# A change to a kernel

A Trainium2 kernel in Tile. Each change is traced through the code before it is run; then its result is given, and at the end why.

## The inputs

From the reference program:

~~~python
D_MODEL = 2048
BATCH = 1
SEQ = 256
DEPTH = 2
MOBA_WIDTH = D_MODEL // 2
MOBA_HEAD_DIM = 64
MOBA_HEADS = MOBA_WIDTH // MOBA_HEAD_DIM
MOBA_BLOCK = 256
MOBA_TOPK = 3
MOBA_Q_CHUNK = 16
ROPE_THETA = 500000.0
ROPE_DIM = MOBA_HEAD_DIM // 4
GMLP_WIDTH = D_MODEL - MOBA_WIDTH
GMLP_CHUNK = 128
GMLP_GROUP_DIM = 128
GMLP_GROUPS = GMLP_WIDTH // GMLP_GROUP_DIM
GMLP_LN_EPS = 1e-5
EVEN_IN_WIDTH = 3 * MOBA_WIDTH + 2 * GMLP_WIDTH
RWKV_HEAD_DIM = 64
RWKV_HEADS = D_MODEL // RWKV_HEAD_DIM
DECAY_LORA = 96
AAA_LORA = 96
MV_LORA = 64
GATE_LORA = 256
RWKV_GN_EPS = 64e-5
D_FF = ((8 * D_MODEL // 3 + 255) // 256) * 256
CONV_WIDTH = 3
NORM_EPS = 1e-6
N_EVEN = (DEPTH + 1) // 2
N_ODD = DEPTH // 2
N_VRES = max(N_ODD - 1, 0)
kernel_name = 'hybrid_moba_gmlp_rwkv7_convffn'
_first_inputs = setup_inputs
_narrow_inputs = setup_inputs
~~~

The reference program's inputs, by name, type and shape:

~~~text
x: float32 [1, 256, 2048]
mix_norm_g: float32 [2, 2048]
ffn_norm_g: float32 [2, 2048]
final_norm_g: float32 [2048]
even_w_in: float32 [1, 2048, 5120]
even_w_out: float32 [1, 2048, 2048]
sgu_ln_g: float32 [1, 1024]
sgu_ln_b: float32 [1, 1024]
sgu_w: float32 [1, 8, 128, 128]
sgu_b: float32 [1, 8, 128]
rwkv_mu: float32 [1, 6, 2048]
rwkv_w_rkv: float32 [1, 3, 2048, 2048]
rwkv_w_o: float32 [1, 2048, 2048]
rwkv_w0: float32 [1, 2048]
rwkv_w1: float32 [1, 2048, 96]
rwkv_w2: float32 [1, 96, 2048]
rwkv_a0: float32 [1, 2048]
rwkv_a1: float32 [1, 2048, 96]
rwkv_a2: float32 [1, 96, 2048]
rwkv_g1: float32 [1, 2048, 256]
rwkv_g2: float32 [1, 256, 2048]
rwkv_k_k: float32 [1, 2048]
rwkv_k_a: float32 [1, 2048]
rwkv_r_k: float32 [1, 2048]
rwkv_gn_g: float32 [1, 2048]
rwkv_gn_b: float32 [1, 2048]
rwkv_v0: float32 [0, 2048]
rwkv_v1: float32 [0, 2048, 64]
rwkv_v2: float32 [0, 64, 2048]
ffn_w_up: float32 [2, 2048, 11264]
ffn_conv_w: float32 [2, 3, 5632]
ffn_conv_b: float32 [2, 5632]
ffn_w_down: float32 [2, 5632, 2048]
~~~

## The kernel

This version passes the check below. Parts that the changes do not touch are left out, as marked.

~~~python
import math
from contextlib import ExitStack
import numpy as np
import concourse.bass as bass
import concourse.tile as tile
from concourse import bass_utils, bacc, mybir
from concourse._compat import with_exitstack
F32 = mybir.dt.float32
F32R = mybir.dt.float32r
AF = mybir.ActivationFunctionType
ALU = mybir.AluOpType
AX = mybir.AxisListType
PSUM = bass.MemoryType.PSUM
P = 128
D = 2048
S = 256
KT = D // P
DFF = 5632
FT = DFF // P
NEG = -1.0e30
VEC = {}
def _vec_layout():
    off = 0
    for name, n in (("mix0", 16), ("ffn0", 16), ("mix1", 16), ("ffn1", 16), ("fin", 16),
                    ("mu", 96), ("w0", 16), ("a0", 16), ("kk", 16), ("ka", 16), ("rk", 16),
                    ("gnb", 16), ("cw0", 132), ("cb0", 44), ("cw1", 132), ("cb1", 44)):
        VEC[name] = off
        off += n
    return off
NVEC = _vec_layout()
CST = {"ident": 0, "cos": 128, "sin": 384, "amask": 640, "tril": 1024}
NCST = 1024 + 128
LEVELS = (2, 4, 8, 16)
CSR = {"aq": 0, "m1": 256, "eye": 288, "lev": 320, "par": 384, "sel": 386, "rst": 388}
NCSR = 388 + 4 * 65
DEC = math.exp(-0.5) / 2
KO = 12
BANKS = {"pd": 2, "pa": 1, "sc": 3}
class Trunk:
    def __init__(self, ctx, tc, a):
        self.ctx, self.tc, self.nc, self.a = ctx, tc, tc.nc, a
        nc = self.nc
        self.const = ctx.enter_context(tc.tile_pool(name="const", bufs=1))
        self.xpool = ctx.enter_context(tc.tile_pool(name="xpool", bufs=1))
        self.wpool = ctx.enter_context(tc.tile_pool(name="wpool", bufs=1))
        self.spool = ctx.enter_context(tc.tile_pool(name="spool", bufs=1))
        self.ps = ctx.enter_context(tc.tile_pool(name="ps", bufs=1, space=PSUM))
        self.turn = 0
        self.x2 = [self.xpool.tile([P, 2, S], F32, name=f"x{k}") for k in range(KT // 2)]
        self.x = [self.x2[k // 2][:, k % 2] for k in range(KT)]
        self.vec = self.const.tile([P, NVEC], F32, name="vec")
        nc.sync.dma_start(self.vec[:, 0:16], a["vec"][:, 0:16])
        self.ident = self.const.tile([P, 128], F32, name="ident")
        self.mean_col = self.const.tile([P, 1], F32, name="mean_col")
        nc.gpsimd.memset(self.mean_col, 1.0 / D)
        warm = self.spool.tile([P, 1], F32, name="warm")
        nc.scalar.activation(warm, self.mean_col, AF.Gelu)
        self.mhalf = self.const.tile([P, 16], F32, name="mhalf")
        nc.gpsimd.memset(self.mhalf, -0.5)
    def bank(self, tag):
        return self.ps.tile([P, 512], F32, name=tag, bufs=BANKS[tag])
    def twin(self):
        return self.ps.tile([P, 2, 512], F32, name="pp")
    def dense_bank(self):
        self.turn += 1
        if self.turn % 4 < 2:
            return self.bank("pd")
        if self.turn % 4 == 2:
            self.two = self.twin()
        return self.two[:, self.turn % 2]
    def v(self, name, i=0, n=1):
        o = VEC[name] + i
        return self.vec[:, o:o + n]
    def load_w(self, src, n, np_=P):
        nc = self.nc
        raw = self.wpool.tile([P, 1024], F32, name="w_raw", bufs=4)
        if isinstance(src, list):
            n *= len(src)
            for i, s in enumerate(src):
                nc.sync.dma_start(raw[:np_, i * s.shape[-1]:(i + 1) * s.shape[-1]], s)
        else:
            nc.sync.dma_start(raw[:np_, :n], src)
        hi = self.wpool.tile([P, 1024], F32R, name="w_hi", bufs=3)
        lo = self.wpool.tile([P, 1024], F32R, name="w_lo", bufs=3)
        halves = [(slice(None, np_), slice(j, min(j + 512, n))) for j in range(0, n, 512)]
        for h in halves:
            nc.scalar.copy(hi[h], raw[h])
        for h in halves:
            nc.vector.tensor_sub(lo[h], raw[h], hi[h])
        return hi, lo
    def feed(self, blocks, pieces):
        nc = self.nc
        for src in blocks:
            n = src.shape[-1]
            raw = self.wpool.tile([P, 1024], F32, name="w_raw", bufs=4)
            nc.sync.dma_start(raw[:, :n], src)
            hi = self.wpool.tile([P, 1024], F32R, name="w_hi", bufs=3)
            lo = self.wpool.tile([P, 1024], F32R, name="w_lo", bufs=3)
            self.fed.append((hi, lo))
            for j in range(0, n, 512):
                e = min(j + 512, n)
                nc.scalar.copy(hi[:, j:e], raw[:, j:e])
                yield
            for j in range(0, n, pieces):
                nc.vector.tensor_sub(lo[:, j:j + pieces], raw[:, j:j + pieces], hi[:, j:j + pieces])
                yield
    def dense_f(self, xc, o, sub=2, n=None):
        nc = self.nc
        n = n or len(xc)
        for k in range(n):
            if k % 8 == 0:
                kn = min(8, n - k)
                self.fneed += (kn + 3) // 4
            if k % sub == 0:
                self.fneed += 1
                while self.fdone < self.fneed + AHEAD and next(self.feeder, self) is not self:
                    self.fdone += 1
                if k % 8 == 0:
                    hi, lo = self.fed.pop(0)
            j = k % 8 * P
            h, l = hi[:, j:j + P], lo[:, j:j + P]
            if k < n - 1:
                nc.tensor.matmul(o, h, xc[k], start=k == 0, stop=False)
            nc.tensor.matmul(o[:, 0:S], l, xc[k][:, 0:S], start=False, stop=False)
            if k == n - 1:
                nc.tensor.matmul(o, h, xc[k], start=False, stop=True)
            if (k + 1) % sub == 0:
                yield
    def dense_ag(self, src, xc, ps, mw=P, sub=None, n=None):
        nc = self.nc
        n = n or len(xc)
        w = mw * len(ps)
        step = 1024 // w
        load = lambda k0: self.load_w(src[:, k0 * w:min(k0 + step, n) * w], (min(k0 + step, n) - k0) * w)
        nxt = load(0)
        for k0 in range(0, n, step):
            kn = min(step, n - k0)
            hi, lo = nxt
            for k in range(k0, k0 + kn):
                if k == k0 + kn - 1 and k0 + kn < n:
                    nxt = load(k0 + kn)
                for i, o in enumerate(ps):
                    j = (k - k0) * w + i * mw
                    h, l = hi[:, j:j + mw], lo[:, j:j + mw]
                    xh, xl = xc[k][:, 0:S], xc[k][:, S:2 * S]
# ... lines 146 to 153 left out
                    if k == n - 1:
                        nc.tensor.matmul(o, h, xc[k], start=False, stop=True)
                if sub and (k + 1) % sub == 0:
                    yield
    def dense_a(self, src, xc, mw=P, ms=1, two=True):
        ps = [self.dense_bank()[:mw, 0:S * (1 + two)] for _ in range(ms)]
        for _ in self.dense_ag(src, xc, ps, mw):
            pass
        return ps
    def fold(self, out, o):
        t = self.spool.tile([P, S], F32, name="half", bufs=2)[:o.shape[0]]
        self.nc.scalar.copy(t, o[:, S:2 * S])
        self.nc.vector.tensor_add(out, o[:, 0:S], t)
    def accumulate(self, m, o):
        for h in range(0, o.shape[-1], S):
            self.nc.vector.tensor_add(self.x[m], o[:, h:h + S], self.x[m])
    def dense_bg(self, src, xc, ps, pre=lambda k: None, one=0):
        nc = self.nc
        n = KT
        def load(k0):
            pre(k0)
            cut = 1 if k0 < one else 2
            return [self.load_w(src[:, k * 512:(k + cut) * 512], 512 * cut) for k in range(k0, k0 + 2, cut)]
        nxt = load(0)
        for k0 in range(0, n, 2):
            cut = 1 if k0 < one else 2
            ws = nxt
            for k in (k0, k0 + 1):
                if k == k0 and k0 + 2 < n:
                    nxt = load(k0 + 2)
                j = (k - k0) % cut * 512
# ... lines 185 to 192 left out
    def dense_b(self, src, xc, pre=lambda k: None, one=0):
        ps = [self.dense_bank() for _ in range(2)]
        for _ in self.dense_bg(src, xc, ps, pre, one):
            pass
        return ps
    def norm_begin(self, g, pool, tag):
        self.ng = g
        self.nacc = None
        self.nxc = []
        self.npool, self.ntag = pool, tag
    def norm_square(self, k):
        nc = self.nc
        sq = self.spool.tile([P, S], F32, name="sq", bufs=2)
        nc.scalar.activation(sq, self.x[k], AF.Square)
        if k == KT - 1:
            self.nlast = sq
        elif k == 0:
            self.nacc = self.spool.tile([P, S], F32, name="sqacc")
            nc.gpsimd.tensor_scalar_add(self.nacc, sq, KT * 1e-6)
        else:
            nc.gpsimd.tensor_add(self.nacc, self.nacc, sq)
    def norm_gain(self, k):
        nc = self.nc
        x, g = self.x[k], self.v(self.ng, k)
        if self.ng == "fin":
            if k % 2 == 0:
                self.nxc.append(self.npool.tile([P, 2, S], F32, name=self.ntag))
            nc.scalar.activation(self.nxc[-1][:, k % 2], x, AF.Identity, scale=g)
        elif self.npool is not None:
            t = self.npool.tile([P, 2 * S], F32R, name=self.ntag)
# ... lines 223 to 226 left out
    def norm_feed(self, k):
        self.norm_square(k)
        self.norm_gain(k)
    def rsqrt_cols(self, out, src, eps):
        t = self.spool.tile([P, 16], F32, name="rs_tmp", bufs=2)
        n = out.shape[-1]
        self.nc.gpsimd.tensor_scalar_add(t[:, :n], src, eps)
        self.nc.gpsimd.tensor_tensor(out, t[:, :n], self.mhalf[:, :n], op=ALU.pow)
    def norm_end(self):
        nc = self.nc
# ... lines 237 to 241 left out
        self.rcol = self.spool.tile([P, 2], F32, name="rcol", bufs=2)
        ms = self.spool.tile([P, 2], F32, name="ms", bufs=2)
        nc.vector.tensor_copy(ms, ps[:, 0:2])
        nc.gpsimd.tensor_tensor(self.rcol, ms, self.mhalf[:, 0:2], op=ALU.pow)
        self.rb = self.spool.tile([P, S], F32, name="rb", bufs=1)
        pb = self.bank("pa")
# ... lines 248 to 253 left out
    def split(self, t, src):
        nc = self.nc
        hi, lo = t[:, 0:S], t[:, S:2 * S]
        if len(src.shape) == 3:
            hi, lo = (z.rearrange("p (c t) -> p c t", c=2) for z in (hi, lo))
        nc.scalar.copy(hi, src)
        nc.vector.tensor_sub(lo, src, hi)
    def residual(self, w, xc, ms=1):
        for m in range(0, KT, ms):
            for i, o in enumerate(self.dense_a(w[m // ms], xc, ms=ms, two=len(xc) >= KT and m < KT - 1)):
                self.accumulate(m + i, o)
                self.norm_feed(m + i)
    def first(self, k):
        self.nc.sync.dma_start(self.x2[k // 2], self.a["xT"][k // 2])
        for i in (k, k + 1):
            self.norm_gain(i)
    def even(self, xcp, ypool, ytag):
        nc, a = self.nc, self.a
        yc = [ypool.tile([P, 2 * S], F32R, name=ytag) for _ in range(KT)]
        with self.tc.tile_pool(name="even", bufs=1) as ev:
            self.norm_begin("mix0", xcp, "xc")
            xc = self.nxc
            ps0 = self.dense_b(a["w_evb"][0], xc, self.first, 2)
            for k in range(KT):
                self.norm_square(k)
            nc.sync.dma_start(self.ident, a["cst"][:, 0:128])
            lnb = ev.tile([P, 3, 1024], F32, name="lnb")
            c2 = ev.tile([P, NCST - 128], F32, name="cst2")
            wsT = ev.tile([P, 8, P], F32, name="wsT")
            cc = lambda n, w: c2[:, CST[n] - 128:CST[n] - 128 + w]
            def gains(b):
                cs = slice(512 * b, 512 * b + 512)
                nc.sync.dma_start(lnb[:, 0:2, cs], a["sgu_vec"][:, 0:2, cs].to_broadcast([P, 2, 512]))
            gains(0)
            def consts(k):
                if k == 6:
                    gains(1)
                elif k == 8:
                    nc.sync.dma_start(lnb[:, 2], a["sgu_vec"][:, 2].to_broadcast([P, 1024]))
                elif k == 10:
                    nc.sync.dma_start(wsT, a["sgu_wT"])
                elif k == 12:
                    nc.sync.dma_start(c2, a["cst"][:, 128:NCST])
                elif k == 14:
                    nc.sync.dma_start(self.vec[:, 16:NVEC], a["vec"][:, 16:NVEC])
            self.norm_end()
            vn = ev.tile([P, 2, 1024], F32, name="vn")
            for b in range(2):
                ps = ps0 if b == 0 else self.dense_b(a["w_evb"][b], xc, consts)
                for t in range(2):
                    gv = ev.tile([P, 4, P], F32, name="gv", bufs=2)
                    nc.scalar.activation(gv.rearrange("p a b -> p (a b)"), ps[t], AF.Gelu,
                                         scale=self.rcol[:, t:t + 1])
                    st = ev.tile([P, 4, 6], F32, name="st", bufs=2)
                    mv = ev.tile([P, 4, 2], F32, name="mv", bufs=2)
                    rs = ev.tile([P, 4], F32, name="rs", bufs=2)
# ... lines 310 to 320 left out
            wm = ev.tile([P, 8, P], F32, name="wm")
            nc.vector.tensor_mul(wm, wsT, cc("tril", P).unsqueeze(1).to_broadcast([P, 8, P]))
            for g in range(8):
                o, = self.dense_a(a["w_eva"][g], xc)
                u = ev.tile([P, S], F32, name="u", bufs=2)
                self.fold(u, o)
                nc.gpsimd.tensor_mul(u, u, self.rb)
                nc.scalar.activation(u, u, AF.Gelu)
                pm = self.bank("pa")
# ... lines 330 to 332 left out
                mx = ev.tile([P, 2, P], F32, name="mx", bufs=2)
                nc.vector.tensor_add(mx, pm[:, 0:S].rearrange("p (c t) -> p c t", c=2),
                                     lnb[:, 2, g * P:(g + 1) * P].unsqueeze(1).to_broadcast([P, 2, P]))
                nc.vector.tensor_mul(u, u, mx.rearrange("p c t -> p (c t)"))
                self.split(yc[8 + g], u)
            vt = ev.tile([P, 2, 1024], F32, name="vt")
            for b in range(2):
# ... lines 340 to 343 left out
            w = dict(vt=vt, xc=xc, cc=cc, qs=[ev.tile([P, S], F32, name=f"qs{i}") for i in range(2)])
            for n in ("cos", "sin"):
                w[n] = ev.tile([P, S], F32, name=n)
                nc.gpsimd.tensor_mul(w[n], cc(n, S), self.rb)
            for p in range(10):
                heads = self.heads_in(p, ev, w) if p < 8 else iter(())
                lead(heads, RL)
                weave((self.heads_values(p - 2, ev, w, yc), 3) if p >= 2 else (iter(()), 1),
                      (self.heads_scores(p - 1, ev, w), 4) if 1 <= p < 9 else (iter(()), 1),
                      (heads, 18 - RL))
        return yc[8:] + yc[:8]
    def heads_in(self, p, ev, w):
        nc = self.nc
        q = ev.tile([P, 2, S], F32, name="qk", bufs=3)
        for i in range(2):
            o = self.dense_bank()
            for k, _ in enumerate(self.dense_ag(self.a["w_eva"][8 + 2 * p + i], w["xc"], [o], sub=2)):
                if i and k == 4:
                    nc.vector.tensor_add(q[:, 0], q[:, 0], w["qs"][0])
                yield
            raw = ev.tile([P, S], F32, name="qraw", bufs=2)
            self.fold(raw, o)
            u = ev.tile([P, S], F32, name="qu", bufs=2)
# ... lines 367 to 373 left out
    def heads_scores(self, p, ev, w):
# ... lines 375 to 386 left out
        for h in range(2):
            e = ev.tile([P, 384], F32, name="e", bufs=4)
# ... lines 389 to 392 left out
        for e in es:
            mx = ev.tile([P, 4], F32, name="smx", bufs=4)
# ... lines 395 to 403 left out
    def heads_values(self, p, ev, w, yc):
# ... lines 405 to 408 left out
        for n, (e, mx) in zip(("pa", "sc"), zip(*w.pop(p))):
            rc = ev.tile([P, 2], F32, name="src", bufs=2)
# ... lines 411 to 416 left out
            pT = ev.tile([P, 384], F32, name="pT", bufs=2)
# ... lines 418 to 425 left out
        yield
        self.split(yc[p], po[:, 0:S])
    def ffn(self, l):
        nc, a = self.nc, self.a
        xc, hc = self.nxc, []
        with self.tc.tile_pool(name=f"ffn{l}", bufs=1) as fp:
            for j in range(FT):
# ... lines 433 to 435 left out
                gt = fp.tile([P, 2 + S], F32, name="gt", bufs=2)
                nc.gpsimd.memset(gt[:, 0:2], 0.0)
                self.fold(gt[:, 2:2 + S], og)
                nc.gpsimd.tensor_mul(gt[:, 2:2 + S], gt[:, 2:2 + S], self.rb)
                cv = fp.tile([P, S], F32, name="cv", bufs=2)
                nc.vector.tensor_scalar(cv, gt[:, 0:S], self.v(f"cw{l}", j), self.v(f"cb{l}", j),
# ... lines 442 to 446 left out
                sg = fp.tile([P, S], F32, name="sg", bufs=2)
                nc.scalar.activation(sg, cv, AF.Silu)
                up = fp.tile([P, S], F32, name="up", bufs=2)
                self.fold(up, ou)
                nc.gpsimd.tensor_mul(up, up, self.rb)
                nc.gpsimd.tensor_mul(up, up, sg)
                t = fp.tile([P, 2 * S], F32R, name="hc", bufs=FT)
                self.split(t, up)
# ... lines 455 to 458 left out
    def final(self, out):
        nc = self.nc
        for k, t in enumerate(self.nxc):
            for h in ((0, 1), (1, 2)) if k == 0 else ((0, 2),):
                e, rb = (nc.gpsimd, self.rb) if k % 3 == 2 else (nc.vector, self.pb)
                v = t[:, h[0]:h[1]]
                e.tensor_mul(v, v, rb.unsqueeze(1).to_broadcast([P, h[1] - h[0], S]))
                nc.sync.dma_start(out[k, :, h[0]:h[1]], v)
    def rwkv(self, xcp):
        nc, a, tc = self.nc, self.a, self.tc
        with ExitStack() as es:
            rp = es.enter_context(tc.tile_pool(name="rw", bufs=1))
            mp = es.enter_context(tc.tile_pool(name="rwm", bufs=16))
            cr = rp.tile([P, NCSR], F32, name="csr")
            nc.scalar.dma_start(cr, a["csr"])
            self.cc = lambda n, w, o=0: cr[:, CSR[n] + o:CSR[n] + o + w]
            hv = rp.tile([P, 4, 16], F32, name="hv")
# ... lines 476 to 480 left out
            vt = rp.tile([P, 2, D], F32, name="vt")
            tl = [rp.tile([P, 2 * S], F32R, name=f"tl{i}") for i in range(2)]
            sg = [rp.tile([P, 2 * S], F32R, name=f"sg{i}") for i in range(2)]
            with tc.tile_pool(name="rwh", bufs=1) as hp:
                hd, xv = [], []
                om = hp.tile([P, 16], F32, name="om")
                nc.vector.tensor_scalar(om, self.v("mu", 48, 16), -1.0, 1.0, op0=ALU.mult, op1=ALU.add)
                def spread(t, m):
                    nc.scalar.copy(t[:, 0:S], m)
                    nc.vector.tensor_sub(t[:, S:2 * S], m, t[:, 0:S])
                for k in range(KT):
                    t = hp.tile([P, 2 * S + 1], F32, name=f"hd{k}")
                    nc.gpsimd.memset(t[:, 0:1], 0.0)
                    hd.append(t)
                def first():
                    for k in range(KT):
# ... lines 497 to 499 left out
                        m = hp.tile([P, S], F32, name="mix", bufs=3)
# ... lines 501 to 503 left out
                        t = xcp.tile([P, 2 * S], F32R, name="xc")
# ... lines 505 to 507 left out
                def mix(i, k, pool, tag, bufs):
                    d = hd[k]
                    if i == 1:
                        nc.vector.tensor_sub(d[:, S + 1:2 * S + 1], d[:, 0:S], d[:, 1:S + 1])
                    m = pool.tile([P, S], F32, name=tag, bufs=bufs)
                    nc.vector.scalar_tensor_tensor(m, d[:, S + 1:2 * S + 1], self.v("mu", 16 * i + k),
                                                   d[:, 1:S + 1], op0=ALU.mult, op1=ALU.add)
                    return m
                def mixes(i, out, pool, tag):
                    for k in range(KT):
                        t = pool.tile([P, 2 * S], F32R, name=tag)
                        spread(t, mix(i, k, hp, "mix", 3))
                        out.append(t)
                        yield
                def value(b):
                    ps = [self.dense_bank() for _ in range(2)]
                    yield from self.dense_bg(a["w_v1"][b], xv, ps)
                    for t in range(2):
                        nc.scalar.copy(vt[:, t, b * 512:(b + 1) * 512], ps[t])
                    yield
                def lora(i, src, mw, ms, post):
# ... lines 529 to 534 left out
                    for k in range(KT):
                        if k % step == 0:
                            n = min(step, KT - k) * w
                            raw = self.wpool.tile([P, 1024], F32, name="w_raw", bufs=4)
                            nc.sync.dma_start(raw[:, :n], src[:, k * w:k * w + n])
                        for j in ms_:
                            c = k % step * w + j * mw
                            nc.tensor.matmul(ps[j], raw[:, c:c + mw], xc[k], start=k == 0, stop=k == KT - 1)
                        if k % 4 == 3:
                            for q in range(k + LA - 3, min(k + LA + 1, KT)):
                                xc.append(mix(i, q, hp, "mv", LA))
                                yield
                    post(ps)
                    yield
                def post_w(ps):
                    m = hp.tile([P, S], F32, name="mix", bufs=3)
                    nc.scalar.activation(m[:96], ps[0], AF.Tanh)
                    self.split(tl[0][:96], m[:96])
                def post_a(ps):
                    self.split(tl[1][:96], ps[0])
                def post_g(ps):
                    for i, o in enumerate(ps):
                        m = hp.tile([P, S], F32, name="mix", bufs=3)
                        nc.scalar.activation(m, o, AF.Tanh, scale=0.5)
                        nc.vector.tensor_scalar(m, m, 0.5, 0.5, op0=ALU.mult, op1=ALU.add)
                        self.split(sg[i], m)
                xk, xr = [], []
                mk, mr = mixes(2, xk, mp, "mx"), mixes(0, xr, xcp, "xc")
                lw = lora(1, a["w_l1w"], 96, 1, post_w)
                la = lora(4, a["w_l1a"], 96, 1, post_a)
                lg = lora(5, a["w_l1g"], P, 2, post_g)
                f = first()
                lead(f, 4)
                v0 = value(0)
                for k in range(8):
                    lead(f, 2)
                    lead(v0, 1)
                    if k >= 4:
                        lead(lw, 1)
                weave((v0, 1), (value(1), 9), (lw, 17 - 4), (take(mk, 8), 8))
                weave((value(2), 9), (la, 17), (mk, 8))
                v3 = value(3)
                lead(v3, 1)
                weave((v3, 8), (lg, 17), (mr, MR))
            w = dict(xk=xk, xr=xr, vt=vt, tl=tl, sg=sg)
            with tc.tile_pool(name="rws", bufs=1) as sp:
                yc = []
                def part(n, end=KO):
                    for p in range(len(yc), min(len(yc) + n, end)):
                        t = mp.tile([P, 2 * S], F32R, name="mx")
                        self.split(t, vt[:, :, p * P:(p + 1) * P])
                        yc.append(t)
                def early(m0, m1):
                    for m in range(m0, m1):
                        o = self.bank("pd")
                        yield from self.dense_f(yc, o)
                        self.accumulate(m, o)
                blocks = [a[n][m][:, j:min(j + 1024, w_)] for n, m_, w_ in (("w_kr", 32, D), ("w_o1", KT, KO * P))
                          for m in range(m_) for j in range(0, w_, 1024)]
                self.fed, self.fneed, self.fdone = [], 0, 0
                self.feeder = self.feed(blocks, 2 * P)
                for j in range(9):
                    chain = self.quad(j - 1, sp, w) if j else iter(())
                    tail = self.quad_tail(j - 2, sp, w) if j > 1 else iter(())
                    if j == 8:
                        part(KO)
                        chain = chained(chain, self.quad_tail(7, sp, w))
                        drive(chain, tail, early(0, KT), KT * KO // 2)
                    else:
                        drive(chain, tail, self.quad_in(j, sp, w, part if j == 7 else None), 34)
            part(KT, KT)
            self.norm_begin("ffn1", xcp, "xc")
            self.residual(a["w_o1b"], yc[KO:], 2)
    def mm3(self, o, wh, wl, t, start, stop):
        xh, xl = t[:, 0:S], t[:, S:2 * S]
        k = wh.shape[0]
        self.nc.tensor.matmul(o, wh, xh[:k], start=start, stop=False)
        self.nc.tensor.matmul(o, wh, xl[:k], start=False, stop=False)
        self.nc.tensor.matmul(o, wl, xh[:k], start=False, stop=stop)
    def quad_in(self, j, sp, w, part):
        nc, a, cc, hv = self.nc, self.a, self.cc, self.hv
        tt, act = nc.vector.tensor_tensor, nc.scalar.activation
        c4 = lambda t: t.rearrange("p (c t) -> p c t", c=4)
        flat = lambda t: t.rearrange("p c t -> p (c t)")
        d = dict(E=sp.tile([P, 2, 4, 65], F32, name="E"), Ei=sp.tile([P, 2, 4, 65], F32, name="Ei"),
                 fs=sp.tile([P, 2, 3], F32, name="fs", bufs=2), kk=sp.tile([P, 2, S], F32, name="kkt"),
                 kp=sp.tile([P, 2, S], F32, name="kp"), ta=sp.tile([P, 2, S], F32, name="ta"),
                 n8=sp.tile([P, 2, 2, 4], F32, name="n8", bufs=2), n4=sp.tile([P, 2, 4], F32, name="n4", bufs=2),
                 ar=sp.tile([P, 2, 2, 4, 64], F32, name="ar", bufs=2))
        for z in range(2):
            p = 2 * j + z
            pk = self.bank("pd")
            dk = self.dense_f(w["xk"], pk)
            wh, wl = self.load_w(a["w_l2"][p, :, 0:2 * P], 2 * P)
            yield from take(dk, 3 if z == 0 else 1)
            pz = self.bank("pa")
            for i in range(2):
                self.mm3(pz[:, i * S:(i + 1) * S], wh[:96, i * P:(i + 1) * P], wl[:96, i * P:(i + 1) * P],
                         w["tl"][i], True, True)
            th = sp.tile([P, 4, 65], F32, name="th")
            nc.gpsimd.memset(th[:, :, 0:1], 0.0)
            act(th[:, :, 1:65], c4(pz[:, 0:S]), AF.Tanh, scale=0.5, bias=hv[:, 0, p:p + 1])
            ta = d["ta"][:, z]
            act(ta, pz[:, S:2 * S], AF.Tanh, scale=0.5, bias=hv[:, 1, p:p + 1])
            yield from take(dk, 1)
            nc.vector.tensor_scalar_add(th[:, :, 1:65], th[:, :, 1:65], 1.0)
            cs = sp.tile([P, 4, 65], F32, name="cs")
            nc.vector.tensor_tensor_scan(flat(cs), cc("rst", 260), flat(th), 0.0, op0=ALU.mult, op1=ALU.add)
            yield from take(dk, 1)
            tt(th, cs, cs[:, :, 32:33].to_broadcast([P, 4, 65]), op=ALU.subtract)
            E, Ei = d["E"][:, z], d["Ei"][:, z]
            act(flat(E), flat(th), AF.Exp, scale=-DEC)
            act(flat(Ei), flat(th), AF.Exp, scale=DEC)
            yield from take(dk, 1)
            tt(d["fs"][:, z], E[:, 0:3, 64], Ei[:, 1:4, 0], op=ALU.mult)
            kp = d["kp"][:, z]
            nc.vector.tensor_scalar(kp, ta, hv[:, 2, p:p + 1], hv[:, 3, p:p + 1], op0=ALU.mult, op1=ALU.add)
            nc.vector.tensor_scalar(ta, ta, 0.5, 0.5, op0=ALU.mult, op1=ALU.add)
            nc.gpsimd.tensor_mul(c4(ta), c4(ta), Ei[:, :, 1:65])
            yield from dk
            pr = self.bank("pd")
            dr = self.dense_f(w["xr"], pr)
            yield from take(dr, 1)
            kk = d["kk"][:, z]
            sq = sp.tile([P, S], F32, name="ksq")
            kr = sp.tile([P, S], F32, name="kr", bufs=2)
            self.fold(kr, pk)
            act(kk, kr, AF.Copy, scale=self.v("kk", p))
            act(sq, kr, AF.Square, scale=self.v("kk", p))
            nc.gpsimd.tensor_mul(kp, kr, kp)
            for _ in dr:
                if part and z:
                    part(2)
                yield
            ge = lambda t: t.rearrange("p (g e) t -> p g e t", e=2)
            rr = sp.tile([P, S], F32, name="kr", bufs=2)
            self.fold(rr, pr)
            tt(d["ar"][:, z, :, 0::3], ge(c4(rr)), ge(E)[:, :, :, 1:65], op=ALU.mult)
            nc.vector.scalar_tensor_tensor(rr, rr, self.v("rk", p), kp, op0=ALU.mult, op1=ALU.mult)
            if z == 0:
                w["sums"] = lambda: self.sums((sq, rr), d, 0)
            else:
                self.sums((sq, rr), d, 1)
            w[j] = d
            yield
            if z == 0:
                w["sums"]()
    def sums(self, ts, d, z):
        nc = self.nc
        pb = self.bank("sc")
        for i, t in enumerate(ts):
            for c in range(2):
                nc.tensor.transpose(pb[:, i * S + c * P:i * S + (c + 1) * P], t[:, c * P:(c + 1) * P], self.ident)
        nc.vector.tensor_reduce(d["n8"][:, z].rearrange("p i n -> p (i n)"),
                                pb.rearrange("p (n t) -> p n t", t=64), axis=AX.X, op=ALU.add)
        n4 = d["n4"][:, z]
        nc.gpsimd.tensor_scalar_max(n4, d["n8"][:, z, 0], 1e-24)
        nc.gpsimd.tensor_tensor(n4, n4, self.mhalf[:, 0:4], op=ALU.pow)
    def quad(self, j, sp, w):
        nc, a, cc, vt = self.nc, self.a, self.cc, w["vt"]
        mm, tt = nc.tensor.matmul, nc.vector.tensor_tensor
        Q = range(2)
        hs = [slice(0, 64), slice(64, 128)]
        qs = [slice(32 * q, 32 * q + 32) for q in range(4)]
        c2 = lambda t: t.rearrange("p (c t) -> p c t", c=2)
        flat = lambda t: t.rearrange("p a t -> p (a t)")
        d = w[j]
        ar4 = [d["ar"][:, z].rearrange("p g (e a) t -> p (g e) (a t)", e=2) for z in Q]
        bk = sp.tile([P, 4, 256], F32, name="bk", tag="bkuv")
        pn = self.bank("sc")
        for z in Q:
            for c in range(2):
                for h in range(2):
                    mm(pn[hs[h], z * S + c * P:z * S + (c + 1) * P],
                       d["n4"][:, z, 2 * c + h:2 * c + h + 1].to_broadcast([P, 64]), self.ident,
                       start=True, stop=True)
        kp4 = d["kp"].rearrange("p z (c e t) -> p (z c) e t", c=2, e=2)
        Ei4 = d["Ei"].rearrange("p z (c e) t -> p (z c) e t", e=2)
        for e in range(2):
            nc.gpsimd.tensor_mul(bk[:, :, 192 * e:192 * e + 64], kp4[:, :, e], Ei4[:, :, e, 1:65])
        yield 1
        k2 = flat(d["kk"])
        tt(k2, k2, pn, op=ALU.mult)
        tt(bk[:, :, 64:192], d["ta"].rearrange("p z (c t) -> p (z c) t", c=2),
           d["kk"].rearrange("p z (c t) -> p (z c) t", c=2), op=ALU.mult)
        tt(d["ar"].rearrange("p z g a t -> p (z g) a t")[:, :, 1:3],
           d["kk"].rearrange("p z (g e t) -> p (z g) e t", g=2, e=2),
           d["E"].rearrange("p z (g e) t -> p (z g) e t", e=2)[:, :, :, 0:64], op=ALU.mult)
        yield 2
        AQ = sp.tile([P, 8, 2, P], F32, name="AQ")
        bk4 = [bk[:, 2 * z:2 * z + 2].rearrange("p c (e n) -> p (c e) n", e=2) for z in Q]
        for z in Q:
            if z:
                pp = self.twin()
            pqs = [pp[:, h] if z else self.bank("sc") for h in range(2)]
            for c in range(4):
                for h in range(2):
                    mm(pqs[h][:, c * P:(c + 1) * P], bk4[z][hs[h], c], ar4[z][hs[h], c], start=True, stop=True)
            for h in range(2):
                i = 4 * z + 2 * h
                tt(AQ[:, i:i + 2].rearrange("p i e t -> p i (e t)"), c2(pqs[h]),
                   cc("aq", 2 * P).unsqueeze(1).to_broadcast([P, 2, 2 * P]), op=ALU.mult)
        yield 2.5
        X = sp.tile([P, 8, 32], F32, name="X")
        Z = sp.tile([P, 8, 32], F32, name="Z")
        AT = lambda q, t: AQ[qs[q], :, 1 - q // 2, 32 * (t + q // 2 * 2):32 * (t + q // 2 * 2) + 32]
        for q in range(4):
            (nc.vector if q % 2 else nc.gpsimd).tensor_mul(
                Z[qs[q]], AT(q, q % 2), cc("m1", 32)[qs[q]].unsqueeze(1).to_broadcast([32, 8, 32]))
        tm = sp.tile([P, 2, 3, P], F32, name="tm")
        pts = [self.bank("sc") for _ in Q]
        for z in Q:
            for c in range(3):
                nc.tensor.transpose(pts[z][:, c * P:(c + 1) * P], bk4[z][:, c], self.ident)
            nc.scalar.copy(flat(tm[:, z]), pts[z][:, 0:384])
        tt(Z, Z, cc("eye", 32).unsqueeze(1).to_broadcast([P, 8, 32]), op=ALU.add)
        nc.vector.transpose(flat(X), flat(Z))
        yield 2.5
        for li, b in enumerate(LEVELS):
            fh = lambda t: t.rearrange("p (n two b) -> p n two b", two=2, b=b)[:, :, 0, :]
            pp = self.twin()
            py, pu = pp[:, 0], pp[:, 1]
            for i in range(8):
                for q in range(4):
                    mm(py[qs[q], i * 16:(i + 1) * 16], AT(q, q % 2)[:, i], fh(X[qs[q], i]), start=True, stop=True)
            Y = sp.tile([P, 8, 16], F32, name="Y")
            tt(Y, py[:, 0:128].rearrange("p (i n) -> p i n", i=8),
               cc("lev", 16, 16 * li).unsqueeze(1).to_broadcast([P, 8, 16]), op=ALU.mult)
            yield 1
            for i in range(8):
                for q in range(4):
                    mm(pu[qs[q], i * 16:(i + 1) * 16], Z[qs[q], i], Y[qs[q], i], start=True, stop=True)
            xf = X.rearrange("p i (n two b) -> p (i n) two b", two=2, b=b)[:, :, 0, :]
            tt(xf, pu[:, 0:128].rearrange("p (m b) -> p m b", b=b), xf, op=ALU.add)
            nc.vector.transpose(flat(Z), flat(X))
            yield 1.3
        Z6 = sp.tile([P, 8, 2, 32], F32, name="Z6")
        for i in range(2):
            nc.gpsimd.tensor_mul(Z6[:, :, i], Z, cc("par", 1, i).unsqueeze(2).to_broadcast([P, 8, 32]))
        pp = self.twin()
        py, pu = pp[:, 0], pp[:, 1]
        for i in range(8):
            for q in (0, 2):
                mm(py[qs[q + 1], i * 32:(i + 1) * 32], AT(q, 1)[:, i], X[qs[q], i], start=True, stop=True)
        Y3 = sp.tile([P, 8, 32], F32, name="Y3", tag="Yg")
        nc.vector.tensor_scalar_mul(flat(Y3)[qs[1]], py[qs[1], 0:S], -1.0)
        nc.scalar.mul(flat(Y3)[qs[3]], py[qs[3], 0:S], -1.0)
        vq = vt[:, :, 2 * j * P:2 * (j + 1) * P]
        UV = sp.tile([P, 2, 4, P], F32, name="UV", tag="bkuv")
        for e in range(2):
            nc.gpsimd.tensor_copy(UV[hs[e], :, e::2], vq[hs[e]].rearrange("p c (z n) -> p z c n", z=2))
        yield 1
        for i in range(8):
            for q in (0, 2):
                mm(pu[qs[q], i * 32:(i + 1) * 32], Y3[qs[q + 1], i], Z[qs[q + 1], i], start=True, stop=True)
        nc.vector.tensor_copy(Z6[qs[0], :, 1], pu[qs[0], 0:S].rearrange("p (i n) -> p i n", i=8))
        nc.scalar.copy(Z6[qs[2], :, 1], pu[qs[2], 0:S].rearrange("p (i n) -> p i n", i=8))
        Z = Z6.rearrange("p i two n -> p i (two n)")
        gng = sp.tile([P, 2, P], F32, name="gng", tag="Yg")
        nc.sync.dma_start(gng.rearrange("p z n -> p (z n)"),
                          a["gn_g"][:, 2 * j * P:2 * (j + 1) * P].to_broadcast([P, S]))
        on = sp.tile([P, 2, 4, 64], F32, name="on")
        bv = sp.tile([P, 2, 4, 64], F32, name="bv")
        on2 = on.rearrange("p z (c h) n -> p z c (h n)", c=2)
        s6 = sp.tile([P, 2, 4, 6], F32, name="s6")
        mv = sp.tile([P, 8, 2], F32, name="mv4")
        d.update(gng=gng, on=on, on2=on2, bv=bv, mv=mv)
        yield 1
        fss = sp.tile([P, 3, 4], F32, name="fss")
        for h in range(2):
            nc.gpsimd.tensor_mul(fss[:, :, h::2].rearrange("p c z -> p z c"), d["fs"],
                                 cc("sel", 1, h).unsqueeze(2).to_broadcast([P, 2, 3]))
        po = self.twin()
        for c in range(4):
# ... lines 809 to 820 left out
            R = sp.tile([P, 2, P], F32, name="R", tag="Rg")
            nc.scalar.copy(R[hu], pc[hu])
            if c == 1:
                for z in Q:
                    nc.gpsimd.tensor_mul(bv[:, z].rearrange("p (c h) n -> p c h n", c=2),
                                         vq[:, :, z * P:(z + 1) * P].rearrange("p c (h n) -> p c h n", h=2),
                                         d["n8"][:, z, 1].rearrange("p (c h) -> p c h", c=2).unsqueeze(3)
# ... lines 828 to 846 left out
            if c < 3:
                sn = pU[:, :, P:P + 64]
                if c:
                    sn = sp.tile([P, 2, 64], F32, name="sr")
                    tt(sn, sr, pU[:, :, P:P + 64], op=ALU.add)
                st = sp.tile([P, 4, 64], F32, name="st")
                tt(st.rearrange("p (z h) n -> p z h n", z=2), sn.unsqueeze(2).to_broadcast([P, 2, 2, 64]),
                   fss[:, c].rearrange("p (z h) -> p z h", z=2).unsqueeze(3).to_broadcast([P, 2, 2, 64]), op=ALU.mult)
                if c < 2:
                    sr = sp.tile([P, 2, 64], F32, name="srs")
# ... lines 857 to 859 left out
        self.moments(d, s6, 1)
        yield 1
    def moments(self, d, s6, g):
        for z in range(2):
            for h in range(2):
                i = 2 * g + h
                self.nc.vector.bn_stats(s6[:, z, i], d["on"][:, z, i])
                self.nc.vector.bn_aggr(d["mv"][:, 4 * z + i], s6[:, z, i])
    def quad_tail(self, j, sp, w):
        nc, a, vt, d = self.nc, self.a, w["vt"], w.pop(j)
        c2 = lambda t: t.rearrange("p (c t) -> p c t", c=2)
        on, on2, bv, mv, gng = (d[n] for n in ("on", "on2", "bv", "mv", "gng"))
        on8 = on.rearrange("p z i n -> p (z i) n")
        rs = sp.tile([P, 8], F32, name="rs4")
        self.rsqrt_cols(rs, mv[:, :, 1], 64e-5)
        mb = sp.tile([P, 8], F32, name="mb")
        nc.gpsimd.tensor_scalar_mul(mb, mv[:, :, 0], -1.0)
        nc.gpsimd.tensor_mul(mb, mb, rs)
        yield 1
        yield 1
        for i in range(8):
            nc.scalar.activation(on8[:, i], on8[:, i], AF.Identity, scale=rs[:, i:i + 1], bias=mb[:, i:i + 1])
            if i % 4 == 3:
                z = i // 4
                nc.gpsimd.tensor_mul(on2[:, z], on2[:, z], gng[:, z].unsqueeze(1).to_broadcast([P, 2, P]))
                nc.gpsimd.tensor_add(on[:, z], on[:, z], bv[:, z])
                yield 1
        yield 1
        wh2, wl2 = self.load_w([a["w_l2"][2 * j + z, :, 2 * P:4 * P] for z in range(2)], 2 * P)
        yield 1
        for z in range(2):
            p = 2 * j + z
            wh, wl = (t[:, 2 * z * P:2 * (z + 1) * P] for t in (wh2, wl2))
            pg = self.bank("sc")
            for i in range(2):
                self.mm3(pg[:, 0:S], wh[:, i * P:(i + 1) * P], wl[:, i * P:(i + 1) * P], w["sg"][i], i == 0, i == 1)
            g = sp.tile([P, S], F32, name="g", tag="Rg")
            nc.scalar.copy(g, pg[:, 0:S])
            for c in range(2):
                nc.tensor.transpose(pg[:, S + c * P:S + (c + 1) * P], on2[:, z, c], self.ident)
            nc.vector.scalar_tensor_tensor(vt[:, :, p * P:(p + 1) * P], c2(pg[:, S:2 * S]), self.v("gnb", p), c2(g),
                                           op0=ALU.add, op1=ALU.mult)
            yield 1
CW = 32.2
AHEAD = 5
RL = 5
LA, MR = 8, 14
def take(g, n):
    for _ in range(n):
        if next(g, g) is g:
            return
        yield
def lead(g, n):
    for _ in take(g, n):
        pass
def weave(*gens):
    live = [[g, n, 0] for g, n in gens]
    while live:
        e = min(live, key=lambda t: (t[2] + 0.5) / t[1])
        e[2] += 1
        if next(e[0], live) is live:
            live.remove(e)
def chained(*gens):
    for g in gens:
        yield from g
def drive(chain, side, fill, units):
    done = 0.0
    for wt in chain:
        next(side, None)
        done += wt * units / CW
        while done >= 1:
            next(fill, None)
            done -= 1
    for _ in chained(side, fill):
        pass
@with_exitstack
def tile_trunk(ctx: ExitStack, tc: tile.TileContext, a: dict, out):
    t = Trunk(ctx, tc, a)
    nc = t.nc
    with tc.tile_pool(name="xc", bufs=16) as xcp:
        t.xcp = xcp
        with tc.tile_pool(name="ye", bufs=16) as yp:
            yc = t.even(xcp, yp, "ye")
            t.norm_begin("ffn0", xcp, "xc")
            t.residual(a["w_out0"], yc)
        t.ffn(0)
        t.rwkv(xcp)
        t.ffn(1)
        t.final(out)
def _pack_a(w):
    k, m = w.shape
    return np.ascontiguousarray(
        w.reshape(k // P, P, m // P, P).transpose(2, 1, 0, 3).reshape(m // P, P, k))
def _pack_b(w):
    k, m = w.shape
    return np.ascontiguousarray(
        w.reshape(k // P, P, m // 512, 512).transpose(2, 1, 0, 3).reshape(m // 512, P, (k // P) * 512))
def _col(v):
    return np.asarray(v).reshape(-1, P).T
# ... lines 959 to 999 left out
def layout(x, mix_norm_g, ffn_norm_g, final_norm_g, even_w_in, even_w_out, sgu_ln_g, sgu_ln_b, sgu_w,
# ... lines 1001 to 1004 left out
    a = {}
    a["xT"] = np.ascontiguousarray(n(x)[0].T.reshape(KT // 2, 2, P, S).transpose(0, 2, 1, 3))
    mg, fg, mu = n(mix_norm_g), n(ffn_norm_g), n(rwkv_mu)[0]
    cw, cb = n(ffn_conv_w), n(ffn_conv_b)
# ... lines 1009 to 1018 left out
    perm = (np.arange(16)[:, None] * 64 + d).reshape(-1)
    qp, kp = _pack_a(q[:, perm]), _pack_a(k[:, perm])
    a["w_eva"] = np.concatenate([_pack_a(u), np.stack([qp, kp], 1).reshape(16, P, D)])
    a["w_evb"] = np.concatenate([_pack_b(vg), _pack_b(v)])
    wo = n(even_w_out)[0]
# ... lines 1024 to 1036 left out
    wo = n(rwkv_w_o)[0]
    a["w_o1"] = _pack_a(wo[:KO * P])
    a["w_o1b"] = np.ascontiguousarray(
        wo[KO * P:].reshape(KT - KO, P, 8, 256).transpose(2, 1, 0, 3).reshape(8, P, -1))
    nar = lambda t: np.ascontiguousarray(
        n(t)[0].reshape(KT, P, -1).transpose(1, 0, 2).reshape(P, -1))
    a["w_l1w"], a["w_l1a"] = nar(rwkv_w1), nar(rwkv_a1)
    a["w_l1g"] = nar(rwkv_g1)
# ... lines 1045 to 1051 left out
_RESULT = "out_0_dram"
def kernel(**inputs):
    arrays = layout(**inputs)
    nc = bacc.Bacc("TRN2", target_bir_lowering=False, num_devices=1)
    aps = {k: nc.dram_tensor(k, v.shape, F32, kind="ExternalInput").ap() for k, v in arrays.items()}
    out = nc.dram_tensor(_RESULT, (KT // 2, P, 2, S), F32, kind="ExternalOutput").ap()
    with tile.TileContext(nc) as tc:
        tile_trunk(tc, aps, out)
    r = bass_utils.run_bass_kernel_spmd(nc, [arrays], core_ids=[0])
    y = np.asarray(r.results[0][_RESULT])
    return np.ascontiguousarray(y.transpose(0, 2, 1, 3).reshape(D, S).T)[None]
~~~

## The check

Each version is built for the chip and then run in the instruction-level simulator with its race detector on. The run must end, and the outputs must be finite and agree with the reference within bounds. A version can fail by a data race, a semaphore race, a deadlock, NaN or inf, wrong values, a read of memory that it has not written, or a refusal by the build. The simulator fills memory that was never written with NaN and refuses most reads of bytes that still belong to an earlier tile. Tile gives a tile its slot at its first write; tiles of one tag take their slots in the order in which the code first writes them, while other ready work may be reordered; a deadlock over slots is found when the kernel is built.

## Change 1, to the kernel above

~~~diff
--- before.py
+++ after.py
@@ -113,7 +113,7 @@
                 self.fneed += (kn + 3) // 4
             if k % sub == 0:
                 self.fneed += 1
-                while self.fdone < self.fneed + AHEAD and next(self.feeder, self) is not self:
+                while self.fdone < self.fneed + self.ahead and next(self.feeder, self) is not self:
                     self.fdone += 1
                 if k % 8 == 0:
                     hi, lo = self.fed.pop(0)
@@ -591,18 +591,22 @@
                         self.accumulate(m, o)
                 blocks = [a[n][m][:, j:min(j + 1024, w_)] for n, m_, w_ in (("w_kr", 32, D), ("w_o1", KT, KO * P))
                           for m in range(m_) for j in range(0, w_, 1024)]
-                self.fed, self.fneed, self.fdone = [], 0, 0
+                self.fed, self.fneed, self.fdone, self.ahead = [], 0, 0, AHEAD
                 self.feeder = self.feed(blocks, 2 * P)
+                def lastly():
+                    for _ in range(KO, KT):
+                        part(1, KT)
+                        yield 1
                 for j in range(9):
                     chain = self.quad(j - 1, sp, w) if j else iter(())
                     tail = self.quad_tail(j - 2, sp, w) if j > 1 else iter(())
                     if j == 8:
                         part(KO)
-                        chain = chained(chain, self.quad_tail(7, sp, w))
-                        drive(chain, tail, early(0, KT), KT * KO // 2)
+                        self.ahead = 3
+                        chain = chained(chain, self.quad_tail(7, sp, w), lastly())
+                        drive(chain, tail, early(0, KT), KT * KO // 2, 14)
                     else:
                         drive(chain, tail, self.quad_in(j, sp, w, part if j == 7 else None), 34)
-            part(KT, KT)
             self.norm_begin("ffn1", xcp, "xc")
             self.residual(a["w_o1b"], yc[KO:], 2)
     def mm3(self, o, wh, wl, t, start, stop):
@@ -701,6 +705,11 @@
         d = w[j]
         ar4 = [d["ar"][:, z].rearrange("p g (e a) t -> p (g e) (a t)", e=2) for z in Q]
         bk = sp.tile([P, 4, 256], F32, name="bk", tag="bkuv")
+        kp4 = d["kp"].rearrange("p z (c e t) -> p (z c) e t", c=2, e=2)
+        Ei4 = d["Ei"].rearrange("p z (c e) t -> p (z c) e t", e=2)
+        for e in range(2):
+            nc.gpsimd.tensor_mul(bk[:, :, 192 * e:192 * e + 64], kp4[:, :, e], Ei4[:, :, e, 1:65])
+        yield 3
         pn = self.bank("sc")
         for z in Q:
             for c in range(2):
@@ -708,11 +717,6 @@
                     mm(pn[hs[h], z * S + c * P:z * S + (c + 1) * P],
                        d["n4"][:, z, 2 * c + h:2 * c + h + 1].to_broadcast([P, 64]), self.ident,
                        start=True, stop=True)
-        kp4 = d["kp"].rearrange("p z (c e t) -> p (z c) e t", c=2, e=2)
-        Ei4 = d["Ei"].rearrange("p z (c e) t -> p (z c) e t", e=2)
-        for e in range(2):
-            nc.gpsimd.tensor_mul(bk[:, :, 192 * e:192 * e + 64], kp4[:, :, e], Ei4[:, :, e, 1:65])
-        yield 1
         k2 = flat(d["kk"])
         tt(k2, k2, pn, op=ALU.mult)
         tt(bk[:, :, 64:192], d["ta"].rearrange("p z (c t) -> p (z c) t", c=2),
@@ -720,7 +724,7 @@
         tt(d["ar"].rearrange("p z g a t -> p (z g) a t")[:, :, 1:3],
            d["kk"].rearrange("p z (g e t) -> p (z g) e t", g=2, e=2),
            d["E"].rearrange("p z (g e) t -> p (z g) e t", e=2)[:, :, :, 0:64], op=ALU.mult)
-        yield 2
+        yield 2.5
         AQ = sp.tile([P, 8, 2, P], F32, name="AQ")
         bk4 = [bk[:, 2 * z:2 * z + 2].rearrange("p c (e n) -> p (c e) n", e=2) for z in Q]
         for z in Q:
@@ -734,7 +738,7 @@
                 i = 4 * z + 2 * h
                 tt(AQ[:, i:i + 2].rearrange("p i e t -> p i (e t)"), c2(pqs[h]),
                    cc("aq", 2 * P).unsqueeze(1).to_broadcast([P, 2, 2 * P]), op=ALU.mult)
-        yield 2.5
+        yield 3.5
         X = sp.tile([P, 8, 32], F32, name="X")
         Z = sp.tile([P, 8, 32], F32, name="Z")
         AT = lambda q, t: AQ[qs[q], :, 1 - q // 2, 32 * (t + q // 2 * 2):32 * (t + q // 2 * 2) + 32]
@@ -749,7 +753,7 @@
             nc.scalar.copy(flat(tm[:, z]), pts[z][:, 0:384])
         tt(Z, Z, cc("eye", 32).unsqueeze(1).to_broadcast([P, 8, 32]), op=ALU.add)
         nc.vector.transpose(flat(X), flat(Z))
-        yield 2.5
+        yield 3.5
         for li, b in enumerate(LEVELS):
             fh = lambda t: t.rearrange("p (n two b) -> p n two b", two=2, b=b)[:, :, 0, :]
             pp = self.twin()
@@ -760,14 +764,14 @@
             Y = sp.tile([P, 8, 16], F32, name="Y")
             tt(Y, py[:, 0:128].rearrange("p (i n) -> p i n", i=8),
                cc("lev", 16, 16 * li).unsqueeze(1).to_broadcast([P, 8, 16]), op=ALU.mult)
-            yield 1
+            yield 0.85
             for i in range(8):
                 for q in range(4):
                     mm(pu[qs[q], i * 16:(i + 1) * 16], Z[qs[q], i], Y[qs[q], i], start=True, stop=True)
             xf = X.rearrange("p i (n two b) -> p (i n) two b", two=2, b=b)[:, :, 0, :]
             tt(xf, pu[:, 0:128].rearrange("p (m b) -> p m b", b=b), xf, op=ALU.add)
             nc.vector.transpose(flat(Z), flat(X))
-            yield 1.3
+            yield 1.05
         Z6 = sp.tile([P, 8, 2, 32], F32, name="Z6")
         for i in range(2):
             nc.gpsimd.tensor_mul(Z6[:, :, i], Z, cc("par", 1, i).unsqueeze(2).to_broadcast([P, 8, 32]))
@@ -886,7 +890,6 @@
                 yield 1
         yield 1
         wh2, wl2 = self.load_w([a["w_l2"][2 * j + z, :, 2 * P:4 * P] for z in range(2)], 2 * P)
-        yield 1
         for z in range(2):
             p = 2 * j + z
             wh, wl = (t[:, 2 * z * P:2 * (z + 1) * P] for t in (wh2, wl2))
@@ -900,7 +903,7 @@
             nc.vector.scalar_tensor_tensor(vt[:, :, p * P:(p + 1) * P], c2(pg[:, S:2 * S]), self.v("gnb", p), c2(g),
                                            op0=ALU.add, op1=ALU.mult)
             yield 1
-CW = 32.2
+CW = 34.5
 AHEAD = 5
 RL = 5
 LA, MR = 8, 14
@@ -922,11 +925,11 @@
 def chained(*gens):
     for g in gens:
         yield from g
-def drive(chain, side, fill, units):
+def drive(chain, side, fill, units, more=0):
     done = 0.0
     for wt in chain:
         next(side, None)
-        done += wt * units / CW
+        done += wt * units / (CW + more)
         while done >= 1:
             next(fill, None)
             done -= 1
~~~

### Trace

1. The diff in order.
- `dense_f`: the look-ahead constant becomes `self.ahead`; it steers `w_raw`/`w_hi`/`w_lo` filling.
- `self.ahead` is initialised to 5 before the loop over j and drops to 3 in the block for j == 8. `lastly()` is chained after `quad_tail(7)` and calls `part(1, KT)` four times. `drive` gets `more=14`, and `part(KT, KT)` is removed.
- `quad`: the two `bk` products (tag `bkuv`) move ahead of `pn` (tag `sc`), with `yield 3` between. Other yield weights change.
- `quad_tail`: one yield after `load_w` is removed.
- `CW` becomes 34.5; `drive` divides by `CW + more`.

2. New names. `self.ahead` is set with `self.fed` before any `dense_f` generator runs, as `quad_in` starts in the loop that follows. `lastly` closes over `part`, defined above it. `more` defaults to 0, so the other `drive` call keeps its meaning. Names are in order.

3. Does the moved `bk` code read `kp`, `Ei`, `kk`, `ta` or `E` after `quad_in(j)` has rewritten those single-slot tiles? In `drive`, `yield 3` adds 3*34/34.5 = 2.96, so two `next(fill)` calls run before the chain resumes with `tt(k2, k2, pn, ...)` and the reads of `ta`, `kk` and `E`. In `quad_in` at z = 0, `yield from take(dk, 3)` uses nexts 1 to 3; `act(ta, ...)` comes only on the fourth, and `E` follows later. `kp` and `Ei` are already read before the yield. The old tiles' reads therefore precede the new first writes in code order, and Tile adds the waits. `bk` is written where the previous quad's `UV` held the slot, and that quad's generator has been exhausted by then. Closed.

4. Does dropping the yield in `quad_tail` wedge the three `w_hi` slots? `wh2, wl2` takes one slot and its matmuls now come at once. A 1024-column block costs 2 copies + 4 subtractions = 6 feeder steps; a 512-column block costs 1 + 2 = 3. At `ahead` = 5, the end of a 1024 block could have the next 512 block (3 steps) and two steps of a third block started, filling three slots. With `self.ahead = 3` the feeder reaches only the end of the 512 block, so current block + one ahead + `wh2` make three. In earlier trips all blocks are 1024 columns, and 5 steps do not finish one. Closed by `self.ahead = 3`.

5. `lastly()`. It appends tiles 12 to 15 to `yc`: `for p in range(len(yc), min(len(yc) + n, end))` with n = 1, end = 16. Each `part` splits `vt` columns that `quad_tail(6)` and `quad_tail(7)` have already written in code, since `lastly` is chained last and the side tail is exhausted long before. At the end `yc[KO:]` has four tiles, as `residual(a["w_o1b"], yc[KO:], 2)` needs. The data itself is sound.

6. The same list feeds `early`: `yield from self.dense_f(yc, o)`, unchanged. Inside, `n = n or len(xc)` is evaluated when each m's generator first runs. Can an m start after `lastly` has grown `yc`? Formerly growth came after `drive` had drained `early`, so n was always 12.

7. The count. With n = 12 and sub = 2 each m yields 6 times, so m starts on next 6m + 1: m = 14 on next 85, m = 15 on next 91. Units are 16*12/2 = 96, rate 96/48.5 = 1.979 per unit of weight.
Printed weights of `quad`: 3 + 2.5 + 3.5 + 3.5 + 4*(0.85 + 1.05) + 1 + 1 + 1 = 23.1. The yields in the c loop are left out (lines 828 to 846 and 857 to 859). The old printed weights sum to 20.2 against the old `CW = 32.2`, which suggests 12 for the loop, giving about 35.1.
`quad_tail(7)` gives 1 + 1 + 2 + 1 + 2 = 7. The chain before `lastly` is then about 42.1, and 42.1*1.979 = 83.3, so 83 nexts have been made and m = 13 (next 79 on) is under way.

8. First trip of `lastly`: `part(1, KT)` makes `len(yc)` 13, and `yield 1` raises the count to 85.3. Next 85 starts m = 14 with n = 13. The following trips make 14, 15 and 16 tiles and reach 91.25, where m = 15 starts with n = 16.
How much must the hidden weights differ to avoid this? Next 91 would have to be reached before `lastly`, needing weight 46 there, so nearly 16 from the c loop instead of 12. That does not fit the old `CW`. Any lower loop weight leaves more m's to start late.

9. What m = 14 then does. The `w_o1` blocks per m are `[:, 0:1024]` and `[:, 1024:1536]`, because `w_` is `KO * P` = 1536. The second tile is written only in columns 0:512: `nc.scalar.copy(hi[:, j:e], raw[:, j:e])` with e = 512, and two subtractions of 256 columns. At k = 8 `dense_f` pops that tile. At k = 12, `j = k % 8 * P` = 512, so `h = hi[:, 512:640]` and `l = lo[:, 512:640]` go to the matmul. Nothing in that tile wrote those columns. The slot is shared with earlier `w_hi`/`w_lo` tiles, so the bytes are an earlier tile's leftovers or fill.
For m = 15, k = 12 to 15 read columns 512 to 1023 likewise. `fneed` only asks the feeder for more steps; no step writes those columns.

10. Can anything clip n? `early` passes no `n`, and `dense_f` has no bound from the block width. Had the bytes been readable, rows 1792 to 2047 of the projection would also be wrong, since w_o1b contributes tiles 12 to 15 separately.

11. Remaining: the changed weights only pace interleaving, and `quad_in` is drained by `chained(side, fill)` at the end. Every buffer involved has its order from Tile.

12. Weighing. The slot and ordering suspicions closed at `take(dk, 3)` and `self.ahead = 3`. The growing `yc` is a program-construction fault, independent of schedule: m = 14 and 15 should use more K tiles than their weight blocks hold and read never-written columns of `w_hi`/`w_lo`. The only uncertainty is the hidden c-loop yields. The forecast is a refused read of unwritten or stale tile bytes, ahead of wrong values.

Verdict before the run: it reads memory that it has not written, or goes out of bounds (chance of passing: 6 in 100).

### Result

The version read memory that it had not written, or went out of bounds.

~~~text
RuntimeError: Attempt to read data for sbuf tensor w_lo_20189 (id: 2862) accessed memory that's potentially conflicting with
  - w_lo_20083 (line 98, id: 2846)
~~~

## Trying a fix

Step 9 found this: `w_lo_20189` is the tile whose columns 512 to 639 nobody wrote, and `w_lo_20083` an earlier tile in its slot. At n = 13, k = 12 reads `l` first, hence `w_lo`. The count in `early` must stay `KO`, whatever `yc` holds.

~~~diff
--- before.py
+++ after.py
@@ -588,5 +588,5 @@
                     for m in range(m0, m1):
                         o = self.bank("pd")
-                        yield from self.dense_f(yc, o)
+                        yield from self.dense_f(yc, o, n=KO)
                         self.accumulate(m, o)
                 blocks = [a[n][m][:, j:min(j + 1024, w_)] for n, m_, w_ in (("w_kr", 32, D), ("w_o1", KT, KO * P))
~~~

With `n=KO` each m stops at k = 11, inside the 1536 columns of its `w_o1` row, and tiles 12 to 15 enter only through `w_o1b`. The feeder count returns to 6 + 3 steps per m, so three slots remain enough with `self.ahead = 3`. The failing version already passed the build; the remaining risk is a value fault or race that the refused read hid, which looks small. Chance of passing: 92 in 100.

The patched version passed the check.

The run confirms that fixing the count at `KO` removes the refused read, and that the pacing and slot order pass together with it; a chip run was not made. It cures the fault, adds no ordering, and gives up no overlap and no part of the change. The try's n = 13 rests on a guess at the left-out yields, and the run does not test it. Another printed call, `self.dense_b(a["w_evb"][0], xc, self.first, 2)`, also passes a list that is still being filled, but `dense_bg` takes its count from `n = KT` and not from the list.

## Why change 1 failed

The check's rule decides: the simulator refuses most reads of bytes that still belong to an earlier tile, and the matmul's read of its weights here was refused. Before the change, `part(KT, KT)` stood after `drive`, so `yc` held 12 tiles for as long as `early` ran.

A chip would be harmed (not run): by the code, products with leftover weights would be added to `self.x[m]`.

The trace in hindsight. The forecast was right. Steps 6 to 9 decided it, by the true cause.

The recount holds: 23.1 + 12 + 7 = 42.1, times 96/48.5 gives 83.3, then 85.3 after the first append, so next 85 starts m = 14 with n = 13.

Step 8 is false in "Any lower loop weight leaves more m's to start late". m = 13 starts on next 79, reached at weight 39.9, so only a loop weight below about 9.8 adds another m. From there to 12 the number stays two. Step 4 overstates in "its matmuls now come at once": those of z = 1 follow the `yield 1` that ends z = 0, so `wh2` stays held across one yield.

The loop weight of 12 in step 7 is inferred from the old `CW` over left-out yields. The named `w_lo` supports n = 13. The failing version had passed the build, which is where a deadlock over slots is found, so the slot closure of step 4 was tested there. Its run stopped at the refused read; the patched version passed the whole check with the pacing unchanged.

To carry over. When a change makes a list grow while suspended generators still hold it, find where each takes its length and compare that length with the width of the weight blocks it indexes.
